# A change to a kernel

A Trainium2 kernel in Tile. Each change is traced through the code before it is run; then its result is given, and at the end why.

## The inputs

From the reference program:

~~~python
D_MODEL = 1024
BATCH = 1
SEQ = 512
DEPTH = 1
DEC_BATCH = 1
DEC_SEQ = 64
PAST_LEN = 512
CHUNK = 64
HEAD_DIM = 64
A_HEADS = 8
B_HEADS = 8
IDX_HEADS = 4
IDX_DIM = 64
TOPK_MAX = 256
ROPE_THETA = 500000.0
ROT_DIM = HEAD_DIM // 4
Q_BLOCK = 128
N_GROUPS = 4
EXPERTS_PER_GROUP = 8
N_EXPERTS = N_GROUPS * EXPERTS_PER_GROUP
TOP_K_EXPERTS = 2
D_EXPERT = 256
N_BRANCHES = 2
RMS_EPS = 1e-6
A_WIDTH = A_HEADS * HEAD_DIM
B_WIDTH = B_HEADS * HEAD_DIM
IN_WIDTH = 3 * A_WIDTH + IDX_HEADS * IDX_DIM + IDX_DIM + IDX_HEADS + 3 * B_WIDTH + N_BRANCHES * D_MODEL
kernel_name = 'hybrid_dsa_stickbreak_hmoe_stream_step'
_drawn_inputs = setup_inputs
def setup_inputs(seed: int = 0) -> dict:
    key = jax.random.key(seed)
    ks = jax.random.split(key, 26)
    def nrm(k, shape, scale=1.0):
        return jax.random.normal(k, shape, jnp.float32) * scale
    return {
        'x_prompt': nrm(ks[0], (BATCH, SEQ, D_MODEL)),
        'x_sample': nrm(ks[1], (DEC_BATCH, DEC_SEQ, D_MODEL)),
        'cache_a_k': nrm(ks[2], (DEPTH, DEC_BATCH, PAST_LEN, A_HEADS, HEAD_DIM)),
        'cache_a_v': nrm(ks[3], (DEPTH, DEC_BATCH, PAST_LEN, A_HEADS, HEAD_DIM)),
        'cache_a_kidx': nrm(ks[4], (DEPTH, DEC_BATCH, PAST_LEN, IDX_DIM)),
        'cache_b_k': nrm(ks[5], (DEPTH, DEC_BATCH, PAST_LEN, B_HEADS, HEAD_DIM)),
        'cache_b_v': nrm(ks[6], (DEPTH, DEC_BATCH, PAST_LEN, B_HEADS, HEAD_DIM)),
        'c_prompt': nrm(ks[7], (BATCH, D_MODEL)),
        'c_sample': nrm(ks[8], (DEC_BATCH, D_MODEL)),
        'w_ada': nrm(ks[9], (DEPTH, D_MODEL, 6 * D_MODEL), 0.5 * D_MODEL ** -0.5),
        'b_ada': nrm(ks[10], (DEPTH, 6 * D_MODEL), 0.02),
        'norm1_g': 1.0 + nrm(ks[11], (DEPTH, D_MODEL), 0.02),
        'w_in': nrm(ks[12], (DEPTH, D_MODEL, IN_WIDTH), D_MODEL ** -0.5),
        'qnorm_g': 1.0 + nrm(ks[13], (DEPTH, HEAD_DIM), 0.02),
        'knorm_g': 1.0 + nrm(ks[14], (DEPTH, HEAD_DIM), 0.02),
        'w_up_a': nrm(ks[15], (DEPTH, A_WIDTH, D_MODEL), A_WIDTH ** -0.5),
        'w_up_b': nrm(ks[16], (DEPTH, B_WIDTH, D_MODEL), B_WIDTH ** -0.5),
        'w_out': nrm(ks[17], (DEPTH, D_MODEL, D_MODEL), D_MODEL ** -0.5),
        'norm2_g': 1.0 + nrm(ks[18], (DEPTH, D_MODEL), 0.02),
        'w_rg': nrm(ks[19], (DEPTH, D_MODEL, N_GROUPS), D_MODEL ** -0.5),
        'b_rg': nrm(ks[20], (DEPTH, N_GROUPS), 0.01),
        'w_re': nrm(ks[21], (DEPTH, D_MODEL, N_EXPERTS), D_MODEL ** -0.5),
        'b_re': nrm(ks[22], (DEPTH, N_EXPERTS), 0.01),
        'w_e_gate': nrm(ks[23], (DEPTH, N_EXPERTS, D_MODEL, D_EXPERT), D_MODEL ** -0.5),
        'w_e_up': nrm(ks[24], (DEPTH, N_EXPERTS, D_MODEL, D_EXPERT), D_MODEL ** -0.5),
        'w_e_down': nrm(ks[25], (DEPTH, N_EXPERTS, D_EXPERT, D_MODEL), D_EXPERT ** -0.5),
    }
def setup_inputs(seed=0):
    import zlib
    import numpy as np
    out = dict(_drawn_inputs(seed))
    spreads = {}
    factors = {'cache_a_k': 2.903,
     'cache_a_kidx': 2.841,
     'cache_b_k': 8.0,
     'cache_b_v': 3.18,
     'norm1_g': 2.896,
     'qnorm_g': 8.0,
     'knorm_g': 2.926,
     'norm2_g': 5.411,
     'b_rg': 8.0,
     'b_re': 8.0}
    for name, (base, spread) in spreads.items():
        noise = np.random.default_rng([zlib.crc32(name.encode()), seed]).standard_normal(out[name].shape)
        drawn = base * np.exp(spread * noise) if base else spread * noise
        out[name] = jnp.asarray(drawn.astype(out[name].dtype))
    for name, factor in factors.items():
        out[name] = (out[name] * factor).astype(out[name].dtype)
    return out
~~~

## The kernel

This version passes the check below. Parts that the changes do not touch are left out, as marked.

~~~python
from contextlib import ExitStack
import numpy as np
import concourse.bass as bass
import concourse.tile as tile
from concourse import mybir
from concourse._compat import with_exitstack
F32 = mybir.dt.float32
F32R = mybir.dt.float32r
BF = mybir.dt.bfloat16
I32 = mybir.dt.int32
AF = mybir.ActivationFunctionType
ALU = mybir.AluOpType
AX = mybir.AxisListType
PSUM = bass.MemoryType.PSUM
DRAM = bass.MemoryType.DRAM
D = 1024
SEQ = 512
DEC = 64
PAST = 512
NTOK = SEQ + DEC
NT = 5
EPS = 1e-6
KD = 8
CQA, CKA, CVA, CQI, CQB, CKB, CVB, CG = 0, 512, 1024, 1536, 1860, 2372, 2884, 3396
NEG = -1.0e30
SCORE_OUT = -1.0e38
SCORE_TAKEN = -3.0e38
CAP = 64
NE = 32
FE = 256
OVROWS = 512
NSLOT = NE * CAP
MAXOV = 17
EMPTY = 4096.0
def rows(t):
    return 128 if t < 4 else 64
@with_exitstack
def body(ctx, tc, I, O):
    nc = tc.nc
    pe, dve, act, pool, sp = nc.tensor, nc.vector, nc.scalar, nc.gpsimd, nc.sync
    def open_pool(**kw):
        cm = tc.tile_pool(**kw)
        return cm, cm.__enter__()
    const = ctx.enter_context(tc.tile_pool(name="const", bufs=1))
    work = ctx.enter_context(tc.tile_pool(name="work", bufs=2))
    small = ctx.enter_context(tc.tile_pool(name="small", bufs=4))
    ps = ctx.enter_context(tc.tile_pool(name="ps", bufs=1, space=PSUM))
    dram = ctx.enter_context(tc.tile_pool(name="dram", bufs=1, space=DRAM))
    def bank(tag, bufs):
        return lambda name: ps.tile([128, 512], F32, name=name, tag=tag, bufs=bufs)
    mm_ps, s_ps, tp_ps, av_ps = bank("mm", 2), bank("s", 3), bank("tp", 2), bank("av", 1)
    ident = const.tile([128, 128], F32, name="ident")
    sp.dma_start(ident, I["c_ident"])
    csil = const.tile([16, 128], F32, name="csil")
    sp.dma_start(csil[0:8], I["c_prompt"].rearrange("o (k p) -> (o k) p", p=128))
    sp.dma_start(csil[8:16], I["c_sample"].rearrange("o (k p) -> (o k) p", p=128))
    prow = const.tile([64, 128], F32, name="prow")
# ... lines 58 to 60 left out
    mod_d = dram.tile([2, 4, 1024], F32, name="mod_d")
    ye_d = dram.tile([2 * NTOK, D], F32, name="ye_d")
    ov_d = dram.tile([128, 4], I32, name="ov_d")
    ovf_d = dram.tile([128, 1], F32, name="ovf_d")
    identb = const.tile([128, 128], BF, name="identb")
    dve.tensor_copy(identb, ident)
    pwm = const.tile([128, 8], F32, name="pwm")
    dve.memset(pwm, -0.5)
    zero1 = const.tile([128, 1], F32, name="zero1")
    dve.memset(zero1, 0.0)
    sel0 = const.tile([128, 128], BF, name="sel0")
    dve.memset(sel0, 0.0)
    dve.memset(sel0[0:64, 64:128], NEG)
    wix = const.tile([128, NT, 4], F32, name="wix")
    def evac(i, out, in_):
        if i % 2 == 0:
            act.copy(out, in_)
        else:
            dve.tensor_copy(out, in_)
    def rstd_of(ssq, n, scale, name):
        r = small.tile([128, 8], F32, name=name, tag="rstd")
        p = ssq.shape[0]
        pool.tensor_scalar(r[:p, :n], ssq, scale, EPS, op0=ALU.mult, op1=ALU.add)
        pool.tensor_tensor(r[:p, :n], r[:p, :n], pwm[:p, :n], op=ALU.pow)
        return r[:p, :n]
# ... lines 86 to 89 left out
    cl = const.tile([128, KD, 2, 16], F32, name="cl")
    dve.tensor_copy(cl, tpc[:, 0:16].rearrange("p (g k) -> p k g", g=2)[:, :, :, None].to_broadcast([128, KD, 2, 16]))
    prT = const.tile([128, 64], F32, name="prT")
    dve.tensor_copy(prT, tpc[:, 64:128])
    w8 = ctx.enter_context(tc.tile_pool(name="w8", bufs=1, side="right"))
    V_cm, Vp = open_pool(name="V", bufs=1, side="right")
    wada = I["w_ada"][0].rearrange("(k p) n -> p k n", p=128)
    def ada_step(p, c0, k, pl=None):
        w = (pl or w8).tile([128, 2048], F32, name="wa", tag="raw", bufs=4 if pl else 2)
        sp.dma_start(w, wada[:, k, c0:c0 + 2048])
        for j in range(4):
            pe.matmul(p[32 * j:32 * j + 32, :], cl[:, k].rearrange("p g r -> p (g r)"),
                      w[:, j * 512:(j + 1) * 512], start=(k == 0), stop=(k == KD - 1))
    def ada_rows(p, pl):
        m = pl.tile([128, 512], F32, name="modrow", tag="modrow", bufs=1)
        dve.tensor_copy(m, p)
        return m
    hT_cm, hTp = open_pool(name="hT", bufs=1)
    hT = hTp.tile([128, KD, 1216], F32R, name="hT")
    HP, HS, LS, LP = 0, 512, 576, 640
    x_cm, xp = open_pool(name="xp", bufs=1)
    xnT = xp.tile([128, KD, NTOK], F32, name="xnT")
    xt = {}
    def load_x(t):
        r = rows(t)
        xt[t] = xp.tile([128, D], F32, name="x", tag="x", bufs=3)
        sp.dma_start(xt[t][:r], I["x_prompt"][0, t * 128:t * 128 + r] if t < 4 else I["x_sample"][0])
    def turn_x(t):
        r = rows(t)
        x = xt[t]
        sq = xp.tile([128, D], BF, name="sq", tag="sq", bufs=1)
        ss = small.tile([128, 1], F32, name="ss", tag="ss")
# ... lines 122 to 131 left out
    mod1 = const.tile([128, 2, 2, 8], F32, name="mod1")
    s1 = const.tile([128, 2, 8], F32, name="s1")
    wa0 = {}
    def load_ada(hf, k):
        w = wa0[hf, k] = xp.tile([128, 2, 512], F32, name="wa0", tag="raw", bufs=8)
        sp.dma_start(w, wada[:, k, 0:2048].rearrange("p (v n) -> p v n", v=2)[:, :, hf * 512:(hf + 1) * 512])
    def ada_first(hf):
# ... lines 139 to 144 left out
        m = xp.tile([128, 256], F32, name="m0", tag="m0", bufs=1)
# ... lines 146 to 155 left out
    rope = const.tile([128, NT, 32], F32, name="rope")
    sp.dma_start(rope[:, 0:4, :], I["c_rope"][0:512].rearrange("(t p) c -> p t c", p=128))
    sp.dma_start(rope[0:64, 4, :], I["c_rope"][512:576])
    trib = const.tile([128, 192], BF, name="trib")
    trib_f = xp.tile([128, 192], F32, name="trib_f", tag="modrow", bufs=1)
    sp.dma_start(trib_f, I["c_causal"])
    dve.tensor_scalar(trib, trib_f, -1.0e9, None, op0=ALU.mult)
    gq = const.tile([128, 2, 64], F32, name="gq")
    sp.dma_start(gq[:, 0, :], I["qnorm_g"].to_broadcast([128, 64]))
    sp.dma_start(gq[:, 1, :], I["knorm_g"].to_broadcast([128, 64]))
    def split_weights(src, n, pool_=None, tags=("raw", "whi", "wlo"), bufs=2, slow=()):
        wp = pool_ or w8
        kk = src.shape[0] // 128
        raw = wp.tile([128, kk, n], F32, name="raw", tag=tags[0], bufs=bufs)
        sp.dma_start(raw, src.rearrange("(k p) n -> p k n", p=128))
        hi = wp.tile([128, kk, n], F32R, name="whi", tag=tags[1], bufs=bufs)
        lo = wp.tile([128, kk, n], F32R, name="wlo", tag=tags[2], bufs=bufs)
        for a in range(0, kk, 2):
            act.copy(hi[:, a:a + 2], raw[:, a:a + 2])
            (pool if a in slow else dve).tensor_tensor(lo[:, a:a + 2], raw[:, a:a + 2], hi[:, a:a + 2].bitcast(F32),
                                                       op=ALU.subtract)
        return hi, lo
    def norm_in(k):
        h = xp.tile([128, NTOK], F32, name="h", tag="h", bufs=3)
        for g, a, b in ((0, 0, 512), (1, 512, 576)):
            (pool if k % 4 in (1, 2) else dve).tensor_scalar(h[:, a:b], xnT[:, k, a:b], s1[:, g, k:k + 1],
                                                             mod1[:, g, 0, k:k + 1], op0=ALU.mult, op1=ALU.add)
        act.copy(hT[:, k, 0:576], h)
        dve.tensor_sub(hT[:, k, LP:LP + 576], h, hT[:, k, 0:576].bitcast(F32))
        act.copy(hT[:, k, LS:LS + 64], hT[:, k, LP + 512:LP + 576].bitcast(F32))
# ... lines 186 to 209 left out
    def three(p, n, lhs_hi, lhs_lo, hi, lo):
        for k in range(KD):
            a, b = lhs_hi(k), lhs_lo(k)
            pe.matmul(p[:, :n], a, hi[:, k, :], start=(k == 0), stop=False)
            pe.matmul(p[:, :n], a, lo[:, k, :], start=False, stop=False)
            pe.matmul(p[:, :n], b, hi[:, k, :], start=False, stop=(k == KD - 1))
    def stacked(p, n, lhs, hi, lo):
        for k in range(KD):
            pe.matmul(p[:, :n], lhs(k), hi[:, k, :], start=(k == 0), stop=False)
            pe.matmul(p[:, :n], lhs(k), lo[:, k, :], start=False, stop=(k == KD - 1))
        u = work.tile([64, 324], F32, name="vsum", tag="vsum")
        act.copy(u[:, :n], p[64:128, :n])
        dve.tensor_add(u[:, :n], p[0:64, :n], u[:, :n])
        return u[:, :n]
    pending = []
    def advance():
        for g in list(pending):
            if next(g, True):
                pending.remove(g)
    def flush():
        while pending:
            advance()
    def project(c0, n, handler, order=(4, 0, 1, 2, 3), w=None, banks=(mm_ps, mm_ps)):
        hi, lo = w or split_weights(w_in[:, c0:c0 + n], n)
        for _ in range(2):
# ... lines 235 to 245 left out
    def do_rope(dst, src, t, nh, eng=dve):
        r = rows(t)
        tab = rope[:r, t, None, :]
        a = work.tile([128, 8, 16], F32, name="ra", tag="ra")
        b = work.tile([128, 8, 16], F32, name="rb", tag="rb")
        eng.tensor_tensor(a[:r, :nh], src[:, :, 0:16], tab[:, :, 0:16].to_broadcast([r, nh, 16]), op=ALU.mult)
        eng.tensor_tensor(b[:r, :nh, 0:8], src[:, :, 8:16], tab[:, :, 16:24].to_broadcast([r, nh, 8]), op=ALU.mult)
        eng.tensor_tensor(b[:r, :nh, 8:16], src[:, :, 0:8], tab[:, :, 24:32].to_broadcast([r, nh, 8]), op=ALU.mult)
        eng.tensor_tensor(dst[:, :, 0:16], a[:r, :nh], b[:r, :nh], op=ALU.add)
    def out_rows(o, t, c0, n):
        if t < 4:
            return O[o + "_p"][t * 128:(t + 1) * 128, c0:c0 + n]
        return O[o + "_s"][:, c0:c0 + n]
    def to_T(src, t, c, dst):
        r = rows(t)
        tp = tp_ps("tpq")
        for j in range(2):
            pe.transpose(tp[:, j * 128:j * 128 + r], src[:r, j * 128:(j + 1) * 128], ident[:r, :r])
        evac(t, dst, tp[:, 0:256].rearrange("p (j c) -> p j c", j=2)[:, :, :r])
    def normed_handler(c, gi, out, dst_p, dst_s):
        def f(t, p):
            r = rows(t)
            if t % 2:
                y = work.tile([128, 4, 64], F32, name="yn", tag="yh", bufs=3)
            else:
                y = Wp.tile([128, 4, 64], F32, name="yn", tag="wb", bufs=3)
            src = p[:r].rearrange("p (h d) -> p h d", h=4)
            sq = work.tile([128, 4, 64], F32, name="sqh", tag="sqh")
            act.activation(sq[:r], src, AF.Square)
            dve.tensor_mul(y[:r], src, gq[:r, gi, None, :].to_broadcast([r, 4, 64]))
            ss = small.tile([128, 4], F32, name="ssh", tag="ssh")
# ... lines 277 to 290 left out
    def plain_handler(c, out, dst_p, dst_s):
        def f(t, p):
            r = rows(t)
            y = work.tile([128, 256], F32, name="yp", tag="yh", bufs=3)
            act.copy(y[:r], p[:r])
            if out:
                sp.dma_start(out_rows(out, t, c * 256, 256), y[:r])
            yield
            if t < 4:
                to_T(y, t, c, dst_p[:, 2 * c:2 * c + 2, t * 128:t * 128 + 128])
            else:
                to_T(y, t, c, dst_s[:, 2 * c:2 * c + 2, 512:576])
        return f
    def v_handler(c, out, dst):
        def f(t, p):
            r = rows(t)
            d = dst[:r, t, c * 256:(c + 1) * 256]
            act.copy(d, p[:r])
            sp.dma_start(out_rows(out, t, c * 256, 256), d)
            yield
        return f
    T_cm, Tp = open_pool(name="Tp", bufs=1)
    def v_tile(name):
        return Vp.tile([128, KD * 324], F32, name=name, tag="v", bufs=3)[:, 0:NT * 512]
    def qkv_tiles():
        return (Tp.tile([128, 4, NTOK], F32, name="qT", tag="qT"), Tp.tile([128, 4, SEQ], F32, name="kT", tag="kT"),
                Tp.tile([128, 4, PAST + DEC], F32, name="kS", tag="kS"),
                Tp.tile([128, 4, 512], F32, name="vc", tag="vc"))
    def cache_kT(src, dst):
        raw = w8.tile([128, 4, 512], F32, name="craw", tag="raw", bufs=2)
        sp.dma_start(raw, src.rearrange("o b (c p) h d -> p (o b c) (h d)", p=128))
        for pr in range(4):
            tp = tp_ps("tpc")
            for c in range(4):
                pe.transpose(tp[:, c * 128:(c + 1) * 128], raw[:, c, pr * 128:(pr + 1) * 128], ident)
            evac(pr, dst[:, pr, 0:512], tp)
    sel, acc = {0: sel0}, {}
    for t in range(1, 5):
        nk = (t + 1) * 128 if t < 4 else 576
        sel[t] = Tp.tile([128, nk], BF, name=f"sel{t}")
        acc[t] = Tp.tile([128, nk], F32, name=f"acc{t}")
    X_cm, Xp = open_pool(name="Xp", bufs=1)
    qiT = Xp.tile([128, 2, NTOK], F32, name="qiT")
    kiT = Xp.tile([128, SEQ], F32, name="kiT")
    kiS = Xp.tile([128, PAST + DEC], F32, name="kiS")
    kir = w8.tile([128, 4, 2, 64], F32, name="kir", tag="raw", bufs=2)
# ... lines 337 to 342 left out
    def qk_handler(t, p):
        r = rows(t)
        q = work.tile([128, 4, 64], F32, name="qk", tag="yh", bufs=3)
        kk = work.tile([128, 2, 64], F32, name="kk", tag="kk")
# ... lines 347 to 358 left out
        tp = tp_ps("tpi")
# ... lines 360 to 362 left out
    def scores(t):
        r = rows(t)
        nk = (t + 1) * 128 if t < 4 else 576
        for h in range(4):
            j = h % 2
            q = qiT[64 * j:64 * j + 64, h // 2, t * 128:t * 128 + r]
            rel = Xp.tile([128, 576], F32, name="rel", tag="rel", bufs=2)
# ... lines 370 to 382 left out
    def choose():
        for i in range(18):
            for t in (4, 3, 2, 1):
                if i < (16 if t < 4 else 18):
                    r = rows(t)
                    m8 = small.tile([128, 8], F32, name="m8", tag="m8")
                    dve.max(m8[:r], acc[t][:r])
                    dve.match_replace(acc[t][:r], m8[:r], acc[t][:r], SCORE_TAKEN)
        for t in (4, 3, 2, 1):
            r = rows(t)
            for j in range(1 if t < 4 else 2):
                dve.tensor_scalar(sel[t][64 * j:64 * j + r], acc[t][:r], -2.0e38, NEG, op0=ALU.is_gt, op1=ALU.mult)
# ... lines 395 to 403 left out
    def ada_filler(i, k):
        def f():
            if k == 0:
                ada_p[i] = s_ps("adas")
            ada_step(ada_p[i], 2048 * (i + 1), k)
            if k == KD - 1:
                ada_finish(i, ada_p[i])
        return f
    def ada_finish(i, p):
        m = ada_rows(p, Wp)
        br = Wp.tile([128, 512], F32, name="brow", tag="brow", bufs=1)
# ... lines 415 to 418 left out
        if i == 1:
            g2row = Wp.tile([64, 512], F32, name="g2row", tag="brow", bufs=1)
# ... lines 421 to 427 left out
    def transposed(E, nk):
        tp = tp_ps("tpe")
        n = nk // 128
        for c in range(n):
            pe.transpose(tp[:, c * 128:(c + 1) * 128], E[:, c * 128:(c + 1) * 128], ident)
        PT = Wp.tile([128, 640], F32, name="PT", tag="PT", bufs=3)
        act.copy(PT[:, :nk], tp[:, :nk])
        return PT
    def transposed_s(E):
        PT = Wp.tile([128, 640], F32, name="PT", tag="PT", bufs=3)
        tp = tp_ps("tpe")
        for c in range(4):
            pe.transpose(tp[:, c * 128:(c + 1) * 128], E[:, c * 128:(c + 1) * 128], ident)
        act.copy(PT[:, :512], tp)
        tp = tp_ps("tpe")
        pe.transpose(tp[:64, :128], E[:, 512:576], ident)
        act.copy(PT[:64, 512:640], tp[:64, :128])
        return PT
    def skewed(items, lags=(0, 2, 3)):
        for i in range(len(items) + lags[-1]):
            advance()
            for g, lag in enumerate(lags):
                if 0 <= i - lag < len(items):
                    items[i - lag][g]()
    def out_bank(t):
        return (av_ps if t % 2 else mm_ps)("o")
# ... lines 454 to 457 left out
            def scores():
                s = s_ps("sa")
                pe.matmul(s[:, :nk], qT[64 * j:64 * j + 64, c, t * 128:(t + 1) * 128],
                          kT[64 * j:64 * j + 64, c, 0:nk], start=True, stop=not probs["mask"])
                if probs["mask"]:
                    pe.matmul(s[:, nk - 128:nk], identb, trib[:, 0:128], start=False, stop=True)
                st["e", c, j] = probs["f"](t, nk, [s], 0)
            def turn():
                st["pt", c, j] = transposed(st["e", c, j], nk)
            def values():
                if (c, j) == (0, 0):
                    st["o"] = out_bank(t)
                o = st["o"]
                for kc in range(t + 1):
                    pe.matmul(o[64 * j:64 * j + 64, c * 128:(c + 1) * 128],
                              v[:, kc, (2 * c + j) * 64:(2 * c + j + 1) * 64],
                              st["pt", c, j][:, kc * 128:(kc + 1) * 128], start=(kc == 0), stop=(kc == t))
                if (c, j) == (3, 1):
                    dve.tensor_copy(oT[:, :, t * 128:(t + 1) * 128], o.rearrange("p (c q) -> p c q", c=4))
# ... lines 477 to 480 left out
        def first():
            s2 = s_ps("s2")
            for c in range(4):
                for j in range(2):
                    pe.matmul(s2[64 * j:64 * j + 64, c * 64:(c + 1) * 64], qT[64 * j:64 * j + 64, c, 512:576],
                              kS[64 * j:64 * j + 64, c, 512:576], start=True, stop=not probs["mask"])
                if probs["mask"]:
                    pe.matmul(s2[:, c * 64:(c + 1) * 64], identb, trib[:, 128:192], start=False, stop=True)
            st["pre"] = probs["pre"](s2)
        def pair(c):
            def scores():
                if c == 0:
                    first()
                s = s_ps("ss")
                for j in range(2):
                    pe.matmul(s[64 * j:64 * j + 64, :], qT[64 * j:64 * j + 64, c, 512:576],
                              kS[64 * j:64 * j + 64, c, 0:512], start=True, stop=True)
                st["e", c] = probs["f"](4, 576, [s, st["pre"]], c)
            def turn():
                st["pt", c] = transposed_s(st["e", c])
# ... lines 501 to 515 left out
    def softmax_pre(s2):
        x2 = Wp.tile([128, 2, 256], F32, name="x2", tag="pre", bufs=1)
        dve.tensor_copy(x2[:, 0], s2[:, 0:256])
        return x2
    def softmax_probs(t, nk, s, c):
        X = Wp.tile([128, 577], F32, name="X", tag="wa", bufs=3)
        mn = small.tile([128, 2], F32, name="mn", tag="mn")
# ... lines 523 to 530 left out
        sm = small.tile([128, 2], F32, name="sm", tag="sm")
# ... lines 532 to 535 left out
    def stick_pre(s2):
        kb = Wp.tile([128, 2, 256], F32, name="kbp", tag="pre", bufs=1)
        act.activation(kb[:, 0], s2[:, 0:256], AF.Sigmoid, scale=-0.125)
        act.activation(kb[:, 1], s2[:, 0:256], AF.Sigmoid, scale=0.125)
        return kb
    def stick_probs(t, nk, s, c):
        K = Wp.tile([128, 577], F32, name="K", tag="wa", bufs=3)
        B = Wp.tile([128, 576], F32, name="B", tag="wb", bufs=3)
# ... lines 544 to 556 left out
    def o_tile(name):
        return v_tile(name)[:, 0:4 * NTOK].rearrange("p (c q) -> p c q", c=4)
# ... lines 559 to 594 left out
    for nm, src in (("b", obT), ("a", oaT)):
        hl = Gp.tile([128, 2, 4, NTOK], F32R, name="o" + nm + "hl")
# ... lines 597 to 600 left out
    T8p = ctx.enter_context(tc.tile_pool(name="T8", bufs=5, side="right"))
    G1_cm, G1p = open_pool(name="G1", bufs=1, side="right")
    def bcast(pool_, v, g, tag):
        b = pool_.tile([128, D], F32, name=f"bc{v}{g}", tag=tag)
        sp.dma_start(b, mod_d[g, v:v + 1, :].to_broadcast([128, D]))
        return b
    g1 = [bcast(G1p, 0, 0, "g1p"), bcast(G1p, 0, 1, "g1s")]
    mT = [T8p.tile([128, KD, 256 if t < 4 else 128], F32R, name=f"mT{t}", tag="t8") for t in range(NT)]
    zrow = Gp.tile([128, D], F32, name="zrow")
    pool.memset(zrow, 0.0)
    zero_rows = [ye_d[128 * i:128 * i + 128] for i in range(9)]
    for pc in range(4):
        sg = {}
        for nm, g0 in (("a", 0), ("b", 1024)):
# ... lines 615 to 618 left out
            for cc in range(2):
                sgt = Gp.tile([128, NTOK], F32, name="sg", tag="sg", bufs=5)
# ... lines 621 to 655 left out
    Yp = ctx.enter_context(tc.tile_pool(name="Yp", bufs=1))
    y = Yp.tile([128, NT, D], F32, name="y")
# ... lines 658 to 660 left out
    wr = Yp.tile([128, KD, 36], F32, name="wr")
    sp.dma_start(wr[:, :, 0:4], I["w_rg"][0].rearrange("(k p) n -> p k n", p=128))
    sp.dma_start(wr[:, :, 4:36], I["w_re"][0].rearrange("(k p) n -> p k n", p=128))
    brt = Yp.tile([128, 36], F32, name="brt")
    sp.dma_start(brt[:, 0:4], I["b_rg"].to_broadcast([128, 4]))
    sp.dma_start(brt[:, 4:36], I["b_re"].to_broadcast([128, 32]))
    tri = Yp.tile([128, 128], F32, name="tri")
    sp.dma_start(tri, I["c_tri"])
    ones = Yp.tile([128, 128], F32, name="ones")
    dve.memset(ones, 1.0)
    iot = Yp.tile([128, 128], F32, name="iot")
    pool.iota(iot, pattern=[[1, 128]], base=0, channel_multiplier=0, allow_small_or_imprecise_dtypes=True)
    desc = Yp.tile([128, 32], F32, name="desc")
    dve.tensor_scalar(desc, iot[:, 0:32], -1.0, 32.0, op0=ALU.mult, op1=ALU.add)
    iot64 = Yp.tile([128, 128], F32, name="iot64")
    pool.iota(iot64, pattern=[[0, 2], [1, 64]], base=0, channel_multiplier=0, allow_small_or_imprecise_dtypes=True)
    val = Yp.tile([128, 2, NT, 2], F32, name="val")
# ... lines 678 to 681 left out
    slotf = Yp.tile([128, NT, 2], F32, name="slotf")
    lgg = Yp.tile([128, NT, 4], F32, name="lgg")
    lge = Yp.tile([128, NT, 32], F32, name="lge")
    dve.memset(lgg[64:128, 0], 0.0)
    dve.memset(lge[64:128, 0], 0.0)
    g2 = Yp.tile([128, 2, 512], F32, name="g2")
    E1 = ctx.enter_context(tc.tile_pool(name="E1", bufs=2))
    Z_cm, Zp = open_pool(name="Zp", bufs=1)
    a2s, sh2s = bcast(Zp, 2, 1, "A2"), bcast(Zp, 1, 1, "sh2")
    modr = Zp.tile([32, 128], F32, name="modr")
# ... lines 692 to 698 left out
    modc = Zp.tile([128, 2, 2, KD], F32, name="modc")
    dve.tensor_copy(modc, tpm2[:, 0:32].rearrange("p (g v k) -> p g v k", g=2, v=2))
    wrs = Zp.tile([128, 2, KD, 36], F32, name="wrs")
    cst = Zp.tile([128, 2, 36], F32, name="cst")
    shb = Zp.tile([128, KD, 128], F32, name="shb", tag="h2", bufs=2)
# ... lines 704 to 711 left out
    order = (4, 0, 1, 2, 3)
    pos = {t: i for i, t in enumerate(order)}
    def out_part(t, pc, w):
# ... lines 715 to 717 left out
        cs = slice(pc * 256, (pc + 1) * 256)
        tm = work.tile([128, 256], F32, name="tm", tag="yh", bufs=3)
# ... lines 720 to 726 left out
    def route(t, a2, sh2):
# ... lines 728 to 730 left out
        for half in range(2):
# ... lines 732 to 735 left out
            yT = Zp.tile([128, 4, 128], F32, name="yT", tag="yT", bufs=2)
# ... lines 737 to 740 left out
        h = Zp.tile([128, D], F32, name="h2", tag="h2", bufs=2)
        ss = small.tile([128, 1], F32, name="ss2", tag="ss")
# ... lines 743 to 746 left out
        def finish():
            h2[t] = T8p.tile([128, 2 if t < 4 else 1, D], F32R, name="h2hl", tag="t8")
# ... lines 749 to 762 left out
    R = Yp.tile([128, 8, NT], F32, name="R")
    q = Yp.tile([128, 5, NT, 32], F32, name="rq")
    q4 = Yp.tile([128, 2, NT, 4], F32, name="rq4")
    M = Yp.tile([128, NT, 32], F32, name="M")
    top = Yp.tile([128, NT, 2], F32, name="top")
    rank = Yp.tile([128, NT, 2], F32, name="rank")
    ov = Yp.tile([128, 2, NT, 2], F32, name="ov")
    def choose_slots(a, b):
        n = b - a
        def over(x, m):
            return x[:, :, None].to_broadcast([128, n, m])
# ... lines 774 to 795 left out
        for p in range(a):
            pe.matmul(rk[:, 0:32 * n], ones, M[:, p, None, :].to_broadcast([128, n, 32]), start=(p == 0), stop=False)
        pe.matmul(rk[:, 0:32 * n], tri, M[:, a:b].rearrange("p t e -> p (t e)"), start=(a == 0), stop=(n == 1))
        for p in range(a, b - 1):
            pe.matmul(rk[:, 32 * (p + 1 - a):32 * n], ones, M[:, p, None, :].to_broadcast([128, b - p - 1, 32]),
                      start=False, stop=(p == b - 2))
        rkv = rk[:, 0:32 * n].rearrange("p (t e) -> p t e", t=n)
        for i in range(2):
            dve.tensor_mul(q[:, i, a:b], rkv, q[:, 3 + i, a:b])
            dve.reduce_sum(rank[:, a:b, i], q[:, i, a:b], axis=AX.X)
        dve.tensor_scalar(ov[:, 0, a:b], top[:, a:b], -float(OVROWS - CAP),
                          float(NSLOT - CAP + 32 * (OVROWS - CAP)), op0=ALU.mult, op1=ALU.add)
        dve.scalar_tensor_tensor(ov[:, 1, a:b], rank[:, a:b], float(CAP), ov[:, 0, a:b], op0=ALU.is_ge, op1=ALU.mult)
        dve.scalar_tensor_tensor(ov[:, 0, a:b], top[:, a:b], -float(CAP), rank[:, a:b], op0=ALU.mult, op1=ALU.add)
        dve.scalar_tensor_tensor(slotf[:, a:b], ov[:, 0, a:b], 32.0 * CAP, ov[:, 1, a:b], op0=ALU.add, op1=ALU.add)
        if a == 0:
            dve.tensor_copy(slotf[64:128, 0], slotf[0:64, 0])
    def choice_weights():
        ds = q4[:, 1]
        dve.tensor_sub(ds, lgg, R[:, 0, :, None].to_broadcast([128, NT, 4]))
        act.activation(ds, ds, AF.Exp)
        dve.reduce_sum(R[:, 4], ds, axis=AX.X)
        dve.tensor_sub(R[:, 5], R[:, 3], R[:, 2])
        act.activation(R[:, 6], R[:, 5], AF.Exp)
        dve.scalar_tensor_tensor(R[:, 7], R[:, 6], 1.0, R[:, 4], op0=ALU.add, op1=ALU.mult)
        dve.reciprocal(val[:, 1, :, 0], R[:, 7])
        dve.tensor_mul(val[:, 1, :, 1], val[:, 1, :, 0], R[:, 6])
    def one_hot(base, n, a, b, keep):
        if a == 0:
            keep["adj"] = small.tile([128, NT, 2], F32, name="adj", tag="adj", bufs=2)
            keep["oh"] = Yp.tile([128, NT, 128], F32R, name="ohg", tag="ohg", bufs=2)
        adj, oh = keep["adj"], keep["oh"]
        dve.tensor_scalar(adj[:, a:b], slotf[:, a:b], base, None, op0=ALU.subtract)
        for t in range(a, b):
            dve.tensor_scalar(oh[:, t, :n], iot[:, :n], adj[:, t, 0:1], None, op0=ALU.is_equal)
            dve.scalar_tensor_tensor(oh[:, t, :n], iot[:, :n], adj[:, t, 1:2], oh[:, t, :n].bitcast(F32),
                                     op0=ALU.is_equal, op1=ALU.add)
    def slot_table():
        tb = s_ps("tb")
        first = True
        for t in range(NT):
            for i in range(2):
                r = rows(order[t])
                hot = small.tile([128, 128], F32, name="hot", tag="hot", bufs=2)
                rhs = small.tile([128, 2, 32], F32, name="rhs", tag="rhs", bufs=2)
# ... lines 841 to 843 left out
                pe.matmul(tb[:, 0:64], hot[:r], rhs[:r].rearrange("p v e -> p (v e)"),
                          start=first, stop=(t == NT - 1 and i == 1))
                first = False
        dve.tensor_scalar(rowc[:, 0], tb[:, 0:32], EMPTY, None, op0=ALU.add)
        dve.tensor_copy(rowc[:, 1], tb[:, 32:64])
        row_indices(rowc[:, 0], rowc[:, 1], NE, sidx, wslot)
    wg_ = I["w_e_gate"][0].rearrange("e (p k) f -> e p k f", k=KD)
    wu_ = I["w_e_up"][0].rearrange("e (p k) f -> e p k f", k=KD)
    wd_ = I["w_e_down"][0].rearrange("e (p k) d -> e p k d", k=2)
    def load_expert(e, i):
        out = []
        for nm, src, k, n in (("g", wg_, KD, FE), ("u", wu_, KD, FE), ("d", wd_, 2, D)):
            if i % 3 == 0:
                w = E1.tile([128, k, n], F32, name="we" + nm, tag="w" + nm, bufs=1)
            else:
                w = w8.tile([128, k, n], F32, name="we" + nm, tag={"g": "raw", "u": "whi", "d": "wlo"}[nm], bufs=2)
            out.append((w, src[e].rearrange("e p k f -> (e p) k f") if len(src[e].shape) == 4 else src[e], k // 2))
        for a in range(2):
            for w, src, k in out[0:2]:
                sp.dma_start(w[:, a * k:a * k + k], src[:, a * k:a * k + k])
        sp.dma_start(out[2][0], out[2][1])
        return [w for w, _, _ in out]
    for pc in range(2):
        for t in order:
            out_part(t, pc, wo[pc])
    wo = [split_weights(w_out[:, pc * 256:(pc + 1) * 256], 256) for pc in (2, 3)]
    for t in order:
        for pc in (2, 3):
            out_part(t, pc, wo[pc - 2])
# ... lines 873 to 878 left out
        if t == 4:
            route(t, a2s, sh2s)
            late.pop(0)()
            a2p, sh2p = bcast(Zp, 2, 0, "A2"), bcast(Zp, 1, 0, "sh2")
            ahead = {e: load_expert(e, e) for e in range(3)}
        else:
            route(t, a2p, sh2p)
# ... lines 886 to 891 left out
    pcol = Yp.tile([128, 4], F32, name="pcol")
    pool.iota(pcol[:, 0:1], pattern=[[0, 1]], base=0, channel_multiplier=1, allow_small_or_imprecise_dtypes=True)
    half = Yp.tile([128, 1], F32, name="half")
    dve.tensor_scalar(half, pcol[:, 0:1], 64.0, None, op0=ALU.is_ge)
    ovrow = Yp.tile([1, 128, 4], I32, name="ovrow")
    def overflow_blocks():
# ... lines 898 to 900 left out
        ovt = Yp.tile([128, 5, 32], F32, name="ovt")
        cnt, nb, cum = ovt[:, 0], ovt[:, 1], ovt[:, 2]
        dve.tensor_copy(cnt, pc_[:, 0:32])
        dve.tensor_scalar(nb, cnt, float(CAP), None, op0=ALU.is_gt)
        for b in range(2, 9):
            dve.scalar_tensor_tensor(nb, cnt, float(CAP * b), nb, op0=ALU.is_gt, op1=ALU.add)
        dve.tensor_tensor_scan(cum, nb, zero1.to_broadcast([128, 32]), initial=0.0, op0=ALU.add, op1=ALU.add)
        dve.tensor_scalar(ovt[:, 3], cum, pcol[:, 0:1], 0.0, op0=ALU.is_le, op1=ALU.add, accum_out=pcol[:, 1:2])
        dve.scalar_tensor_tensor(ovt[:, 4], cum, pcol[:, 0:1], nb, op0=ALU.is_le, op1=ALU.mult, accum_out=pcol[:, 2:3])
        dve.tensor_sub(pcol[:, 3:4], pcol[:, 0:1], pcol[:, 2:3])
        ovi = Yp.tile([128, 4], I32, name="ovi")
        ovf = Yp.tile([128, 2], F32, name="ovf")
        dve.tensor_copy(ovi[:, 0:1], pcol[:, 1:2])
        dve.scalar_tensor_tensor(ovf[:, 0:1], pcol[:, 1:2], float(OVROWS // CAP), pcol[:, 3:4], op0=ALU.mult, op1=ALU.add)
        dve.memset(ovi[:, 1:2], 0)
        dve.tensor_copy(ovi[:, 2:3], cum[:, 31:32])
        dve.memset(ovi[:, 3:4], 0)
        dve.tensor_scalar(ovf[:, 1:2], ovf[:, 0:1], float(CAP), float(NSLOT), op0=ALU.mult, op1=ALU.add)
        act.dma_start(ov_d, ovi)
        act.dma_start(ovf_d, ovf[:, 1:2])
        act.dma_start(ovrow, ov_d.rearrange("(o a) b -> o a b", o=1))
    def row_indices(row, wt, n, sct, wps):
        f = Yp.tile([128, 4, 32], F32, name="ixf", tag="ixf")
        dve.tensor_scalar(f[:, 0, :n], row, 2.0, half, op0=ALU.mult, op1=ALU.add)
        dve.tensor_copy(sct, f[:, 0, :n])
        dve.tensor_scalar(f[:, 1, :n], row, float(SEQ), None, op0=ALU.is_ge)
        dve.tensor_scalar(f[:, 2, :n], row, float(NTOK), None, op0=ALU.is_ge)
        dve.scalar_tensor_tensor(f[:, 3, :n], row, float(NTOK + SEQ), f[:, 1, :n], op0=ALU.is_ge, op1=ALU.add)
        dve.tensor_sub(f[:, 1, :n], f[:, 3, :n], f[:, 2, :n])
        dve.tensor_mul(wps[:, 1, :n], wt, f[:, 1, :n])
        dve.tensor_sub(wps[:, 0, :n], wt, wps[:, 1, :n])
    sidx = Yp.tile([128, NE], I32, name="sidx")
    wslot = Yp.tile([128, 2, NE], F32, name="wslot")
    rowc = Yp.tile([128, 2, NE], F32, name="rowc")
    Z_cm.__exit__(None, None, None)
    G1_cm.__exit__(None, None, None)
    Ep = ctx.enter_context(tc.tile_pool(name="Ep", bufs=2))
    def gathered_T(base, n, oh=None):
        if oh is None:
            oh = {}
            one_hot(base, n, 0, NT, oh)
        oh = oh["oh"]
        xg = Ep.tile([128, D], F32, name="xg", tag="xg")
        for hf in range(2):
            p = mm_ps("pxg")
            for t in order:
                for i in range(2 if t < 4 else 1):
                    pe.matmul(p[:n, :], oh[:, pos[t], :n], h2[t][:, i, hf * 512:(hf + 1) * 512],
                              start=(t == 4), stop=(t == 3 and i == 1))
            act.copy(xg[:n, hf * 512:(hf + 1) * 512], p[:n, :])
        xT = Ep.tile([128, KD, 128], F32, name="xT", tag="xT")
        xv = xg.rearrange("s (p k) -> s k p", k=KD)
        for hf in range(2):
            tp = tp_ps("tpg")
            for kk in range(4):
                pe.transpose(tp[:, kk * 128:kk * 128 + n], xv[:n, hf * 4 + kk, :], ident[:n, :n])
            evac(1, xT[:, hf * 4:hf * 4 + 4, :n], tp.rearrange("p (k c) -> p k c", k=4)[:, :, :n])
        return xT
    def expert(xT, c0, w, wp, ws):
        gu = s_ps("gu")
        for k in range(KD):
            for j in range(2):
                pe.matmul(gu[64 * j:64 * j + 64, 0:FE], xT[:, k, c0:c0 + CAP], w[j][:, k, :],
                          start=(k == 0), stop=(k == KD - 1))
        sl = Ep.tile([128, FE], F32, name="sl", tag="sl")
        act.activation(sl[64:128], gu[0:64, 0:FE], AF.Silu)
        dve.tensor_mul(sl[64:128], sl[64:128], gu[64:128, 0:FE])
        av = sl.rearrange("s (p k) -> s k p", k=2)
        ta = av_ps("ta")
        for k in range(2):
            pe.transpose(ta[:, k * 64:(k + 1) * 64], av[64:128, k, :], ident[64:128, 64:128])
        aT = Ep.tile([128, 2, CAP], F32, name="aT", tag="aT")
        act.copy(aT, ta[:, 0:128].rearrange("p (k c) -> p k c", k=2))
        dn = s_ps("dn")
        for k in range(2):
            for j in range(2):
                pe.matmul(dn[64 * j:64 * j + 64, :], aT[:, k, :], w[2][:, k, j * 512:(j + 1) * 512],
                          start=(k == 0), stop=(k == 1))
        ye = Ep.tile([128, 2, 512], F32, name="ye", tag="ye")
        dve.scalar_tensor_tensor(ye[:, 0], dn, wp, g2[:, 0], op0=ALU.mult, op1=ALU.mult)
        dve.scalar_tensor_tensor(ye[:, 1], dn, ws, g2[:, 1], op0=ALU.mult, op1=ALU.mult)
        dve.tensor_add(ye[:, 0], ye[:, 0], ye[:, 1])
        return ye[:, 0]
    ye_rows = ye_d.rearrange("r (j c) -> (r j) c", j=2)
    puts = []
    def put_rows(ye, idx_ap):
        st = pool.indirect_dma_start(out=ye_rows, out_offset=bass.IndirectOffsetOnAxis(ap=idx_ap, axis=0),
                                     in_=ye, in_offset=None, bounds_check=4 * NTOK - 1, oob_is_err=False)
        for o in puts:
            tc.declare_no_dep(st.ins, o.ins, reason="every slot holds a row of its own")
        puts.append(st)
    for pr_ in range(NE // 2 - 1):
        xT = gathered_T(128.0 * pr_, 128, hots if pr_ == 0 else None)
        if pr_ == 0:
            slot_table()
        if pr_ == 2:
            overflow_blocks()
        for e2 in range(2):
            e = 2 * pr_ + e2
            w = ahead.pop(e) if e in ahead else load_expert(e, e)
            put_rows(expert(xT, 64 * e2, w, wslot[:, 0, e:e + 1], wslot[:, 1, e:e + 1]), sidx[:, e:e + 1])
    last = (NE - 2, NE - 1)
    wl = {e: load_expert(e, e) for e in last}
    xT_last = gathered_T(64.0 * last[0], 128)
    ohT = Ep.tile([128, 2, NT, 128], F32R, name="ohT", bufs=1)
    for e in last:
        adj = small.tile([128, NT, 2], F32, name="adj", tag="adj", bufs=2)
        dve.tensor_scalar(adj, slotf, float(CAP * e), None, op0=ALU.subtract)
        for t in range(NT):
            r = rows(order[t])
            hot = small.tile([128, 128], F32, name="hot", tag="hot", bufs=2)
            dve.tensor_scalar(hot[:r], iot64[:r], adj[:r, t, 0:1], None, op0=ALU.is_equal)
            dve.scalar_tensor_tensor(hot[:r], iot64[:r], adj[:r, t, 1:2], hot[:r], op0=ALU.is_equal, op1=ALU.add)
            tp = tp_ps("tpo")
            pe.transpose(tp[:, 0:r], hot[:r], ident[:r, :r])
            act.copy(ohT[:, e - last[0], t, 0:r], tp[:, 0:r])
    nov = nc.values_load(ovrow[0:1, 0, 2:3], min_val=0, max_val=MAXOV,
                         skip_runtime_bounds_check_because="at most 1152 routed rows in blocks of 64")
    with tc.For_i(0, nov, 1) as it:
        ent = nc.values_load(ovrow[0:1, bass.ds(it, 1), 0:1].rearrange("o a b -> o (a b)"), min_val=0, max_val=NE - 1,
                             engines=[mybir.EngineType.SP],
                             skip_runtime_bounds_check_because="counts experts whose blocks come before")
        base = Yp.tile([128, 1], F32, name="base")
        sp.dma_start(base, ovf_d[bass.ds(it, 1), :].to_broadcast([128, 1]))
        adj = small.tile([128, NT, 2], F32, name="adj", tag="adj", bufs=2)
        dve.tensor_scalar(adj, slotf, base, None, op0=ALU.subtract)
        tb = s_ps("tbo")
        for t in range(NT):
            for i in range(2):
                r = rows(order[t])
                hot = small.tile([128, 128], F32, name="hot", tag="hot", bufs=2)
                dve.tensor_scalar(hot[:r], iot64[:r], adj[:r, t, i:i + 1], None, op0=ALU.is_equal)
                pe.matmul(tb[:, 0:2], hot[:r], val[:r, :, t, i], start=(t == 0 and i == 0), stop=(t == NT - 1 and i == 1))
        idf = Yp.tile([128, 2], F32, name="idf")
        dve.tensor_scalar(idf[:, 0:1], tb[:, 0:1], EMPTY, None, op0=ALU.add)
        dve.tensor_copy(idf[:, 1:2], tb[:, 1:2])
        idi = Yp.tile([128, 1], I32, name="idi")
        wsl = Yp.tile([128, 2, 1], F32, name="wsl")
        row_indices(idf[:, 0:1], idf[:, 1:2], 1, idi, wsl)
        xT = gathered_T(base, 64)
        ye = expert(xT, 0, load_expert(bass.ds(ent, 1), 2), wsl[:, 0], wsl[:, 1])
        pool.indirect_dma_start(out=ye_rows, out_offset=bass.IndirectOffsetOnAxis(ap=idi[:, 0:1], axis=0),
                                in_=ye, in_offset=None, bounds_check=4 * NTOK - 1, oob_is_err=False)
    z = {}
    for t in order:
        r = rows(t)
        z[t] = T8p.tile([128, 2, D], F32, name="z", tag="t8")
        sp.dma_start(z[t][:r], ye_d.rearrange("(i q) d -> q i d", i=2)[t * 128:t * 128 + r])
    for i, e in enumerate(last):
        ye = expert(xT_last, 64 * i, wl[e], wslot[:, 0, e:e + 1], wslot[:, 1, e:e + 1])
        yhl = Ep.tile([128, 2, 512], F32R, name="yhl", tag="yhl", bufs=1)
        act.copy(yhl[:, 0], ye)
        dve.tensor_sub(yhl[:, 1], ye, yhl[:, 0].bitcast(F32))
        for t in order:
            r = rows(t)
            for j in range(2):
                p = mm_ps("pys")
                js = slice(64 * j, 64 * j + 64)
                for k in range(2):
                    pe.matmul(p[:r], ohT[js, i, pos[t], 0:r], yhl[js, k], start=(k == 0), stop=(k == 1))
                cs = slice(512 * j, 512 * j + 512)
                dve.tensor_add(y[:r, t, cs], y[:r, t, cs], p[:r])
    for t in order:
        r = rows(t)
        pool.tensor_tensor(z[t][:r, 0], z[t][:r, 0], z[t][:r, 1], op=ALU.add)
        dve.tensor_add(y[:r, t], y[:r, t], z[t][:r, 0])
        if t < 4:
            act.dma_start(O["y_p"][t * 128:(t + 1) * 128, :], y[:, t])
        else:
            act.dma_start(O["y_s"], y[:64, t])
_INS = ['x_prompt', 'x_sample', 'cache_a_k', 'cache_a_v', 'cache_a_kidx', 'cache_b_k', 'cache_b_v', 'c_prompt',
        'c_sample', 'w_ada', 'b_ada', 'norm1_g', 'w_in', 'qnorm_g', 'knorm_g', 'w_up_a', 'w_up_b', 'w_out',
        'norm2_g', 'w_rg', 'b_rg', 'w_re', 'b_re', 'w_e_gate', 'w_e_up', 'w_e_down']
_OUTS = [('y_p', (1, 512, 1024)), ('y_s', (1, 64, 1024)),
# ... lines 1075 to 1078 left out
_FLAT = {'y_p': "o t d -> (o t) d", 'y_s': "o t d -> (o t) d", 'aki_p': "l b t d -> (l b t) d",
         'aki_s': "l b t d -> (l b t) d"}
def _constants():
    pos = np.concatenate([np.arange(512), 512 + np.arange(64)]).astype(np.float32)
    freqs = (np.float32(500000.0) ** (-np.arange(0, 16, 2, dtype=np.float32) / np.float32(16))).astype(np.float32)
    ang = pos[:, None] * freqs[None, :]
    cos, sin = np.cos(ang).astype(np.float32), np.sin(ang).astype(np.float32)
    r = np.arange(128)
    causal = np.zeros((128, 192), np.float32)
    causal[:, 0:128] = (r[None, :] >= r[:, None])
    causal[:, 128:192] = (np.arange(64)[None, :] >= (r % 64)[:, None])
    return {'c_rope': np.concatenate([cos, cos, -sin, sin], axis=1),
            'c_ident': np.eye(128, dtype=np.float32),
            'c_causal': causal,
            'c_tri': (r[:, None] < r[None, :]).astype(np.float32)}
def kernel(**inputs):
    import concourse.bacc as bacc
    from concourse.bass_utils import run_bass_kernel_spmd
    nc = bacc.Bacc("TRN2", target_bir_lowering=False, num_devices=1)
    arrays, I, O = {}, {}, {}
    feeds = {n: np.ascontiguousarray(inputs[n]) for n in _INS}
    feeds.update(_constants())
    for n, a in feeds.items():
        arrays["in_" + n] = a
        I[n] = nc.dram_tensor("in_" + n, a.shape, mybir.dt.from_np(a.dtype), kind="ExternalInput").ap()
    for n, shape in _OUTS:
        ap = nc.dram_tensor("out_" + n, shape, F32, kind="ExternalOutput").ap()
        O[n] = ap.rearrange(_FLAT.get(n, "l b t h d -> (l b t) (h d)"))
    with tile.TileContext(nc) as tc:
        body(tc, I, O)
# ... lines 1109 to 1111 left out
~~~

## The check

Each version is built for the chip and then run in the instruction-level simulator with its race detector on. The run must end, and the outputs must be finite and agree with the reference within bounds. A version can fail by a data race, a semaphore race, a deadlock, NaN or inf, wrong values, a read of memory that it has not written, or a refusal by the build. The simulator fills memory that was never written with NaN and refuses most reads of bytes that still belong to an earlier tile. Tile gives a tile its slot at its first write; tiles of one tag take their slots in the order in which the code first writes them, while other ready work may be reordered; a deadlock over slots is found when the kernel is built.

## Change 1, to the kernel above

~~~diff
--- before.py
+++ after.py
@@ -940,7 +940,7 @@
             oh = {}
             one_hot(base, n, 0, NT, oh)
         oh = oh["oh"]
-        xg = Ep.tile([128, D], F32, name="xg", tag="xg")
+        xg = Ep.tile([128, D], F32, name="xg", tag="xg", bufs=1)
         for hf in range(2):
             p = mm_ps("pxg")
             for t in order:
@@ -999,13 +999,9 @@
             e = 2 * pr_ + e2
             w = ahead.pop(e) if e in ahead else load_expert(e, e)
             put_rows(expert(xT, 64 * e2, w, wslot[:, 0, e:e + 1], wslot[:, 1, e:e + 1]), sidx[:, e:e + 1])
-    last = (NE - 2, NE - 1)
-    wl = {e: load_expert(e, e) for e in last}
-    xT_last = gathered_T(64.0 * last[0], 128)
-    ohT = Ep.tile([128, 2, NT, 128], F32R, name="ohT", bufs=1)
-    for e in last:
+    def turned(base, ohT):
         adj = small.tile([128, NT, 2], F32, name="adj", tag="adj", bufs=2)
-        dve.tensor_scalar(adj, slotf, float(CAP * e), None, op0=ALU.subtract)
+        dve.tensor_scalar(adj, slotf, base, None, op0=ALU.subtract)
         for t in range(NT):
             r = rows(order[t])
             hot = small.tile([128, 128], F32, name="hot", tag="hot", bufs=2)
@@ -1013,7 +1009,47 @@
             dve.scalar_tensor_tensor(hot[:r], iot64[:r], adj[:r, t, 1:2], hot[:r], op0=ALU.is_equal, op1=ALU.add)
             tp = tp_ps("tpo")
             pe.transpose(tp[:, 0:r], hot[:r], ident[:r, :r])
-            act.copy(ohT[:, e - last[0], t, 0:r], tp[:, 0:r])
+            act.copy(ohT[:, t, 0:r], tp[:, 0:r])
+    def add_rows(ye, ohT):
+        yhl = Ep.tile([128, 2, 512], F32R, name="yhl", tag="yhl", bufs=1)
+        act.copy(yhl[:, 0], ye)
+        dve.tensor_sub(yhl[:, 1], ye, yhl[:, 0].bitcast(F32))
+        for t in order:
+            r = rows(t)
+            for j in range(2):
+                p = mm_ps("pys")
+                js = slice(64 * j, 64 * j + 64)
+                for k in range(2):
+                    pe.matmul(p[:r], ohT[js, pos[t], 0:r], yhl[js, k], start=(k == 0), stop=(k == 1))
+                cs = slice(512 * j, 512 * j + 512)
+                dve.tensor_add(y[:r, t, cs], y[:r, t, cs], p[:r])
+    def store_y():
+        for t in order:
+            if t < 4:
+                act.dma_start(O["y_p"][t * 128:(t + 1) * 128, :], y[:, t])
+            else:
+                act.dma_start(O["y_s"], y[:64, t])
+    last = (NE - 2, NE - 1)
+    wl = {e: load_expert(e, e) for e in last}
+    xT_last = gathered_T(64.0 * last[0], 128)
+    ohT = Ep.tile([128, 2, NT, 128], F32R, name="ohT", tag="ohT", bufs=1)
+    for i, e in enumerate(last):
+        turned(float(CAP * e), ohT[:, i])
+    z = {}
+    for t in order:
+        r = rows(t)
+        if pos[t] < 3:
+            z[t] = w8.tile([128, 2, D], F32, name="z", tag=("raw", "whi", "wlo")[pos[t]], bufs=2)
+        else:
+            z[t] = E1.tile([128, 2, D], F32, name="z", tag=("wg", "wu")[pos[t] - 3], bufs=1)
+        sp.dma_start(z[t][:r], ye_d.rearrange("(i q) d -> q i d", i=2)[t * 128:t * 128 + r])
+    for i, e in enumerate(last):
+        add_rows(expert(xT_last, 64 * i, wl[e], wslot[:, 0, e:e + 1], wslot[:, 1, e:e + 1]), ohT[:, i])
+    for t in order:
+        r = rows(t)
+        pool.tensor_tensor(z[t][:r, 0], z[t][:r, 0], z[t][:r, 1], op=ALU.add)
+        dve.tensor_add(y[:r, t], y[:r, t], z[t][:r, 0])
+    store_y()
     nov = nc.values_load(ovrow[0:1, 0, 2:3], min_val=0, max_val=MAXOV,
                          skip_runtime_bounds_check_because="at most 1152 routed rows in blocks of 64")
     with tc.For_i(0, nov, 1) as it:
@@ -1038,36 +1074,10 @@
         wsl = Yp.tile([128, 2, 1], F32, name="wsl")
         row_indices(idf[:, 0:1], idf[:, 1:2], 1, idi, wsl)
         xT = gathered_T(base, 64)
-        ye = expert(xT, 0, load_expert(bass.ds(ent, 1), 2), wsl[:, 0], wsl[:, 1])
-        pool.indirect_dma_start(out=ye_rows, out_offset=bass.IndirectOffsetOnAxis(ap=idi[:, 0:1], axis=0),
-                                in_=ye, in_offset=None, bounds_check=4 * NTOK - 1, oob_is_err=False)
-    z = {}
-    for t in order:
-        r = rows(t)
-        z[t] = T8p.tile([128, 2, D], F32, name="z", tag="t8")
-        sp.dma_start(z[t][:r], ye_d.rearrange("(i q) d -> q i d", i=2)[t * 128:t * 128 + r])
-    for i, e in enumerate(last):
-        ye = expert(xT_last, 64 * i, wl[e], wslot[:, 0, e:e + 1], wslot[:, 1, e:e + 1])
-        yhl = Ep.tile([128, 2, 512], F32R, name="yhl", tag="yhl", bufs=1)
-        act.copy(yhl[:, 0], ye)
-        dve.tensor_sub(yhl[:, 1], ye, yhl[:, 0].bitcast(F32))
-        for t in order:
-            r = rows(t)
-            for j in range(2):
-                p = mm_ps("pys")
-                js = slice(64 * j, 64 * j + 64)
-                for k in range(2):
-                    pe.matmul(p[:r], ohT[js, i, pos[t], 0:r], yhl[js, k], start=(k == 0), stop=(k == 1))
-                cs = slice(512 * j, 512 * j + 512)
-                dve.tensor_add(y[:r, t, cs], y[:r, t, cs], p[:r])
-    for t in order:
-        r = rows(t)
-        pool.tensor_tensor(z[t][:r, 0], z[t][:r, 0], z[t][:r, 1], op=ALU.add)
-        dve.tensor_add(y[:r, t], y[:r, t], z[t][:r, 0])
-        if t < 4:
-            act.dma_start(O["y_p"][t * 128:(t + 1) * 128, :], y[:, t])
-        else:
-            act.dma_start(O["y_s"], y[:64, t])
+        ohT = Ep.tile([128, NT, 128], F32R, name="ohTo", tag="ohT", bufs=1)
+        turned(base, ohT)
+        add_rows(expert(xT, 0, load_expert(bass.ds(ent, 1), 2), wsl[:, 0], wsl[:, 1]), ohT)
+        store_y()
 _INS = ['x_prompt', 'x_sample', 'cache_a_k', 'cache_a_v', 'cache_a_kidx', 'cache_b_k', 'cache_b_v', 'c_prompt',
         'c_sample', 'w_ada', 'b_ada', 'norm1_g', 'w_in', 'qnorm_g', 'knorm_g', 'w_up_a', 'w_up_b', 'w_out',
         'norm2_g', 'w_rg', 'b_rg', 'w_re', 'b_re', 'w_e_gate', 'w_e_up', 'w_e_down']
~~~

### Trace

1. The diff, hunk by hunk.
 - `xg` in `gathered_T` goes from the `Ep` default of 2 buffers to `bufs=1`.
 - The transposed one-hot code becomes `turned(base, ohT)`, touching tags `adj`, `hot`, `tp` and a destination [128, NT, 128].
 - `add_rows(ye, ohT)` takes over the hi/lo split and the adds into `y` (tags `yhl`, `mm`); `store_y()` takes over the output DMAs.
 - `z`, its loads, experts 30 and 31, the final adds and a `store_y()` now precede `For_i`. `z` leaves tag `t8` for `raw`, `whi`, `wlo` in `w8` and `wg`, `wu` in `E1`.
 - The loop drops its indirect DMA to `ye_rows`; it builds `ohTo` under tag `ohT`, adds into `y` and stores it each trip.
 - The tail after the loop is gone.

2. `xg` with one slot. Pair 0 fills both halves by `act.copy(xg[:n, ...], p[:n, :])`, then eight transposes read it into `xT`. Pair 1's first copy waits for those eight. Do they need anything from pair 1? They need `tp` banks, freed by `evac` into `xT`, a tag with two slots. Pair 1's two `mm` banks may fill meanwhile, but no pair 0 transpose uses `mm`. The same holds for pair 14 and `xT_last`. Slower, with no cycle.

3. Space. `xg` gives back 4096 bytes. `z` is 2·1024·4 = 8192 bytes, equal to the expert weights under the same tags (8·256·4 for g and u, 2·1024·4 for d). `ohT` is 2·5·128·4 = 5120 bytes as before, and `ohTo` needs 2560 in that slot. `yhl` is unchanged. Nothing grows.

4. Slots of `z` in `w8`. By `i % 3`, experts 28, 29 and 31 use `raw/whi/wlo`, and 27 and 30 use `E1`. Writes to `raw` run 28, 29, 31, then `z[4]`. Expert 31 follows a release by 28 or 29, and `z[4]` takes the other once both are released. Both experts precede in the code, so nothing circular arises. `whi` (`z[0]`) and `wlo` (`z[1]`) go alike.

5. Slots of `z` in `E1`. `pos[2]=3` and `pos[3]=4`, giving `wg` and `wu`, one slot each, held by `wl[30]`. The DMA of `z[2]` is written in the code before `expert(xT_last, 0, wl[30], ...)`, whose matmuls free the slot. Is this a cycle? Expert 30 needs `xT_last`, `wl[30]`, `wslot`, `g2`, and `s` and `av` banks, none produced from `z`. `add_rows` needs `ohT`, `yhl`, `mm` and `y`, again no `z`. On SP, the loads of `wl[30]` and `wl[31]` precede the `z` loads, so even an SP queue stopped at `z[2]` holds nothing that expert 30 wants. The first `z` consumers are `pool.tensor_tensor(z[t]...)`, later than both experts. The wait goes one way only.

6. `z` reads `ye_d`. The bytes come from the zeroing through `zero_rows` (partly unseen) and the 30 `put_rows`. The puts carry `declare_no_dep` against each other, and formerly the loop stood between them and these reads. Trainium skill's DMA page says two DMAs through the same engine are not ordered. The declaration names only put pairs (`st.ins`, `o.ins`); the pair of a put and a `z` load is not excluded, and each put writes the tile that `z` reads. The printed lines leave those edges standing. Whether the tracker lets a later put hide an earlier one is builder behaviour not shown. This stays the largest open risk.

7. `turned` before the loop. `i=0, e=30`: base 1920, destination `ohT[:, 0]`; `i=1, e=31`: 1984, `ohT[:, 1]`. These equal the former indices. Trip t=0 is token tile 4, r=64, writing columns 0 to 63; t=4 is token tile 3 with 128. `add_rows` reads `ohT[js, pos[t], 0:r]` with the same r, so no unwritten column is read.

8. `turned(base, ohT)` in the loop. `base` is a [128, 1] F32 tile, already used that way in `dve.tensor_scalar(adj, slotf, base, ...)`. `slotf - base` lies in 0..63 for the block's rows; `iot64` repeats 0..63 twice, so both 64-partition halves hold the same one-hot. `adj` is written three times per trip with two slots: the loop's own is finished by the `tb` matmuls' one-hots, so the third can take its slot. `ohTo` waits for readers of the earlier `ohT`, all before the loop.

9. Values. Did the scatter contribute anything now lost? `z` summed a token's two rows of `ye_d`, overflow rows included. Now overflow rows of `ye_d` keep their zeroed content and the row arrives through `ohTo` transposed times `yhl`. `yhl` has the high and low parts, js selects each output half, and the weights `wsl` are already in `ye`. The result is the same sum in another order. In a partly filled block, empty slots give zero columns in `hot`, zero rows in `xg`, weight zero, and finite zeros. `xT` columns 0 to 63 are written by n=64 and read as `c0=0`, `CAP`. `idi` is written and now unread, harmless.

10. Repeated stores. Stores before the loop and in trip 0 write the same bytes of `O["y_p"]`, issued from ACT without queue order of completion. What orders them? `dve.tensor_add(y[:r, t, cs], ...)` in the trip overwrites what the earlier store reads, so it waits for that DMA's semaphore; by the DMA page of the Trainium skill, the full count of 16 means all data landed. The trip's store of tile t reads that add's result. This chain holds for each t, including `y[:64, 4]`. Between trips the same tile `y` carries the chain and the back edge is a full barrier. With `nov` = 0 the first store is already complete in content.

11. Other residents of the loop. `h2` stays in `t8`; `z` no longer wants it. Loop expert weights use `w8` with `i=2`, whose former holders `wl[31]` and `z` end before the loop. PSUM: `pys` and `pxg` share `mm` in code order, each evacuated by DVE or ACT. `ident`, `iot64`, `val` and `g2` are live. The new output of `act.copy` to F32R SBUF is the form used before. `overflow_blocks` and `slot_table` are partly left out and unchanged.

12. Weighing. No printed line yields a fault. The riskiest new accesses are the `z` loads against unordered puts (only put-to-put edges are waived) and `z[2]` in `wl[30]`'s slot (closed by expert 30 needing no `z`). The double store is closed by the write-after-read on `y`. The forecast is a pass, with a race on `ye_d` as the leading alternative.

Verdict before the run: it passes the check (chance of passing: 73 in 100).

### Result

The version passed the check.

## Why change 1 passed

A near version deadlocked:

~~~text
DeadlockException: Deadlock detected!
Tile z_9662 (needed by I-9663, InstDMACopy from kernel.py::1042) is waiting for a slot of tag 't8' of pool 'T8' (bufs=5); all of that tag's slots are held by h2hl_6825, h2hl_7006, h2hl_7135, h2hl_7263, h2hl_7350.
If the tiles on a line above must be live at the same time, raise bufs= for their tag or give some of them another tag.
  line 1114, in kernel: with tile.TileContext(nc) as tc:
~~~

From that version to this one:

~~~diff
--- before.py
+++ after.py
@@ -1039,5 +1039,8 @@
     for t in order:
         r = rows(t)
-        z[t] = T8p.tile([128, 2, D], F32, name="z", tag="t8")
+        if pos[t] < 3:
+            z[t] = w8.tile([128, 2, D], F32, name="z", tag=("raw", "whi", "wlo")[pos[t]], bufs=2)
+        else:
+            z[t] = E1.tile([128, 2, D], F32, name="z", tag=("wg", "wu")[pos[t] - 3], bufs=1)
         sp.dma_start(z[t][:r], ye_d.rearrange("(i q) d -> q i d", i=2)[t * 128:t * 128 + r])
     for i, e in enumerate(last):
~~~

The easy place to break is the slot that `z` takes now that it is loaded before `tc.For_i(0, nov, 1)`. Tag `t8` has five slots, and each is filled by an `h2hl` tile. The loop still calls `gathered_T(base, 64)`, whose matmuls read `h2[t][:, i, ...]` for all five token tiles, so no `t8` slot is released before the loop. The loop in turn adds into `y` after the code that adds `z`. With `z` in `t8`, the load waits for slots whose last reader comes after it.

The near version's message says this directly: a `z` tile, needed by an `InstDMACopy`, waits for `t8` while `h2hl_6825` and four others hold every slot. In the kernel before the change the same `t8` line was safe because `z` came after the loop, behind the last read of `h2`.

The passing version draws `z` from `raw`, `whi`, `wlo` in `w8` and `wg`, `wu` in `E1`. Their earlier holders are expert weights, whose readers all precede the first read of `z`; expert 30 frees `wg` and `wu` without needing `z`. The deciding rule, that a tile waits until a holder's accessors are done, is Tile's and is shown by the message; the order comes from the code.

The trace in hindsight. The forecast was right. Steps 4 and 5 decided it: they give the holders of each new slot (28, 29, 31 for `raw`; 30 for `wg` and `wu`) and show the waits run one way. Step 11 notes that `h2` stays in `t8`, though without saying that the loop's `gathered_T` would have made that tag fatal. The run settles the doubt of step 6 for the simulator: no race on `ye_d` was reported. It settles nothing about the chip. Step 6 rested partly on the unseen zeroing lines.

To carry over. When loads are moved ahead of a loop, check for each tag they draw from whether the tiles already holding its slots are still read inside that loop; if all are, and the loop in turn depends on what the load feeds, the load cannot get a slot.
